# A change to a kernel

A Trainium2 kernel in Tile. Each change is traced through the code before it is run; then its result is given, and at the end why.

## The inputs

From the reference program:

~~~python
D_MODEL = 1024
BATCH = 1
SEQ = 1024
DEPTH = 1
D_MIX = D_MODEL
D_RWKV = D_MIX // 2
D_CONV = D_MIX - D_RWKV
HEAD_DIM = 64
N_RWKV_HEADS = D_RWKV // HEAD_DIM
N_CONV_GROUPS = D_CONV // HEAD_DIM
W_LORA = 32
A_LORA = 32
V_LORA = 32
G_LORA = 96
CONV_WIDTH = 31
FFN_CONV_WIDTH = 3
D_FF = 2816
GLU_COLS = 2 * D_CONV
RWKV_COLS = 3 * D_RWKV + W_LORA + A_LORA + G_LORA
COLS_FIRST = GLU_COLS + RWKV_COLS
COLS_REST = COLS_FIRST + V_LORA
RMS_EPS = 1e-6
LN_EPS = 1e-5
GN_EPS = 64e-5
kernel_name = "rwkv7_conformer_hymba_convffn_trunk"
_drawn_inputs = setup_inputs
def setup_inputs(seed: int = 0) -> dict:
    key = jax.random.key(seed)
    ks = iter(jax.random.split(key, 40))
    f32 = jnp.float32
    def nrm(shape, scale):
        return jax.random.normal(next(ks), shape, f32) * scale
    def unif(shape, lo, hi):
        return jax.random.uniform(next(ks), shape, f32, lo, hi)
    L, Lr = DEPTH, DEPTH - 1
    return {
        "x": nrm((BATCH, SEQ, D_MODEL), 1.0),
        "w_in_first": nrm((D_MODEL, COLS_FIRST), D_MODEL ** -0.5),
        "mu_first": unif((RWKV_COLS,), 0.0, 1.0),
        "w_in_rest": nrm((Lr, D_MODEL, COLS_REST), D_MODEL ** -0.5),
        "mu_rest": unif((Lr, RWKV_COLS + V_LORA), 0.0, 1.0),
        "vres_v0": nrm((Lr, D_RWKV), 0.5),
        "vres_up": nrm((Lr, V_LORA, D_RWKV), 0.1),
        "decay_w0": unif((L, D_RWKV), -6.0, 1.0),
        "decay_up": nrm((L, W_LORA, D_RWKV), 0.1),
        "iclr_a0": nrm((L, D_RWKV), 0.5),
        "iclr_up": nrm((L, A_LORA, D_RWKV), 0.1),
        "gate_up": nrm((L, G_LORA, D_RWKV), G_LORA ** -0.5),
        "k_k": 0.85 + nrm((L, D_RWKV), 0.05),
        "k_a": 1.0 + nrm((L, D_RWKV), 0.05),
        "r_k": nrm((L, N_RWKV_HEADS, HEAD_DIM), 0.1),
        "lnx_g": 1.0 + nrm((L, D_RWKV), 0.05),
        "lnx_b": nrm((L, D_RWKV), 0.01),
        "cconv_w": nrm((L, CONV_WIDTH, D_CONV), CONV_WIDTH ** -0.5),
        "cconv_b": nrm((L, D_CONV), 0.01),
        "cln_g": 1.0 + nrm((L, D_CONV), 0.05),
        "cln_b": nrm((L, D_CONV), 0.01),
        "w_out": nrm((L, D_MIX, D_MODEL), D_MIX ** -0.5),
        "norm_pre_mix": 1.0 + nrm((L, D_MODEL), 0.05),
        "norm_post_mix": 1.0 + nrm((L, D_MODEL), 0.05),
        "norm_pre_ffn": 1.0 + nrm((L, D_MODEL), 0.05),
        "norm_post_ffn": 1.0 + nrm((L, D_MODEL), 0.05),
        "ffn_up": nrm((L, D_MODEL, 2 * D_FF), D_MODEL ** -0.5),
        "ffn_conv_w": nrm((L, FFN_CONV_WIDTH, 2 * D_FF), FFN_CONV_WIDTH ** -0.5),
        "ffn_conv_b": nrm((L, 2 * D_FF), 0.01),
        "ffn_down": nrm((L, D_FF, D_MODEL), D_FF ** -0.5),
    }
def setup_inputs(seed=0):
    import zlib
    import numpy as np
    out = dict(_drawn_inputs(seed))
    spreads = {}
    factors = {'decay_up': 3.732, 'lnx_b': 8.0, 'cconv_b': 4.803, 'cln_b': 8.0, 'ffn_conv_b': 7.022}
    for name, (base, spread) in spreads.items():
        noise = np.random.default_rng([zlib.crc32(name.encode()), seed]).standard_normal(out[name].shape)
        drawn = base * np.exp(spread * noise) if base else spread * noise
        out[name] = __import__('jax').numpy.asarray(drawn.astype(out[name].dtype))
    for name, factor in factors.items():
        out[name] = (out[name] * factor).astype(out[name].dtype)
    return out
~~~

## The kernel

This version passes the check below. Parts that the changes do not touch are left out, as marked.

~~~python
import math
from contextlib import ExitStack, contextmanager
from itertools import islice
from types import SimpleNamespace
import numpy as np
import concourse.bacc as bacc
import concourse.bass as bass
import concourse.mybir as mybir
import concourse.tile as tile
from concourse.bass_utils import run_bass_kernel_spmd
F32 = mybir.dt.float32
F32R = mybir.dt.float32r
BF16 = mybir.dt.bfloat16
AF = mybir.ActivationFunctionType
ALU = mybir.AluOpType
AX = mybir.AxisListType
PSUM = bass.MemoryType.PSUM
DRAM = bass.MemoryType.DRAM
P = 128
SEQ = 1024
D = 1024
KT = D // P
HALF = 512
QUARTER = 256
CH = 64
NCH = QUARTER // CH
NH = 8
D_RWKV = 512
D_CONV = 512
W_LORA = 32
A_LORA = 32
G_LORA = 96
CONV_W = 31
D_FF = 2816
FT = D_FF // P
GLU = 2 * D_CONV
RMS_EPS = 1e-6
LN_EPS = 1e-5
GN_EPS = 64e-5
DECAY = math.exp(-0.5)
BUFS = {"v": 2, "gd": 1, "pt": 4, "kk": 1, "l8": 5, "ca": 6, "ck": 5, "r": 2,
        "bvg": 2, "mixr": 1, "co": 5, "po": 2, "c": 4, "t2": 2}
EARLY, EVERY = 8, 3
PRIO = {"first": -1000, "top": 500, "rwkv": 1000, "norm": 200000, "conv": 300000, "proj": 400000}
PARAMS = [
    ("mu_r", 4), ("mu_k", 4), ("mu_v", 4), ("mu_wa", 1), ("mu_g", 1),
    ("k_k", 4), ("k_a", 4), ("r_k", 4), ("lnx_g", 4), ("lnx_b", 4),
    ("w0", 4), ("a0", 4), ("cb", 4), ("cln_g", 4), ("cln_b", 4),
    ("pre_mix", 8), ("pre_ffn", 8), ("cw", 4 * CONV_W),
    ("fw", 3 * 2 * FT), ("fb", 2 * FT),
]
POFF = {}
_o = 0
# ... lines 54 to 56 left out
NPAR = _o
CONSTS = [("ident", 128), ("blk", 128), ("mask", 65), ("scan", 256)]
COFF = {}
# ... lines 60 to 63 left out
NCONST = _o
def constants():
    c = np.zeros((P, NCONST), np.float32)
    def put(name, v):
        c[:, COFF[name][0]:COFF[name][1]] = v
    i = np.arange(P)
    put("ident", np.eye(P))
    put("blk", (i[:, None] // 64) == (i[None, :] // 64))
    put("mask", (i[:, None] % CH) <= np.arange(-1, CH)[None, :])
    put("scan", (np.arange(QUARTER) % CH != 0)[None, :])
    return c
class Trunk:
    def __init__(self, ctx, tc, a):
        self.ctx, self.tc, self.nc, self.a = ctx, tc, tc.nc, a
        self.at = dict(PRIO)
        self.n = 0
    def nm(self, s):
        self.n += 1
        return f"{s}_{self.n}"
    @contextmanager
    def stream(self, name):
        old, self.tc.cur_priority = self.tc.cur_priority, self.at[name]
        yield
        self.at[name], self.tc.cur_priority = self.tc.cur_priority, old
    def bank(self, tag="pb"):
        return self.psum.tile([P, 512], F32, tag=tag, bufs=self.banks[tag], name=self.nm(tag))
    def tl(self, tag, shape, dt=F32):
        return self.mix.tile(shape, dt, tag=tag, bufs=BUFS[tag], name=self.nm(tag))
    def par(self, name, j, n=P):
        c = POFF[name] + j
        return self.params[:n, c:c + 1]
    def con(self, name):
        return self.const[:, COFF[name][0]:COFF[name][1]]
    def mm(self, out, lhsT, rhs, start=True, stop=True, skip=False):
        return self.nc.tensor.matmul(out, lhsT, rhs, start=start, stop=stop, skip_group_check=skip)
    def after(self, i, first):
        self.tc.add_manual_dep(
            i.ins, first.ins.name,
            mybir.DependencyInfo(mybir.DependencyClass.NoSync, mybir.DependencyReason.DATA),
            reason="the bank's first matmul clears it")
    def transpose(self, out, in_, n=P):
        self.nc.tensor.transpose(out, in_, self.con("ident")[:n, :n])
    def rstd(self, out, ssum, scale, eps, tag="var"):
        n = out.shape[1]
        v = self.small.tile([P, 8], F32, tag=tag, bufs=2, name=self.nm("var"))
        self.nc.vector.tensor_scalar(v[:, :n], ssum, scale, eps, ALU.mult, ALU.add)
        self.nc.gpsimd.tensor_tensor(out, v[:, :n], self.mhalf[:, :n], ALU.pow)
    def split(self, hi, lo, src, pool=False):
        eng = self.nc.gpsimd if pool else self.nc.vector
        return self.nc.scalar.copy(hi, src), eng.tensor_tensor(lo, src, hi.bitcast(F32), ALU.subtract)
    def weight(self, src, shape, held=False):
        with self.tc.high_priority():
            raw = self.wp.tile(shape, F32, tag="wr", bufs=3, name=self.nm("wr"))
            self.nc.sync.dma_start(raw, src)
            if held:
                hi, lo = (self.hp.tile(shape, F32R, tag="h", name=self.nm("w")) for _ in range(2))
            else:
                hi, lo = (self.wp.tile(shape, F32R, tag=t, bufs=2, name=self.nm(t)) for t in ("wh", "wl"))
            self.split(hi, lo, raw, True)
        return hi, lo
    def setup(self):
        nc, tc, ctx, a = self.nc, self.tc, self.ctx, self.a
        pool = lambda name, **kw: ctx.enter_context(tc.tile_pool(name=name, bufs=1, **kw))
        self.cp = pool("const")
        self.small = ctx.enter_context(tc.tile_pool(name="small", bufs=4))
        self.wp = ctx.enter_context(tc.tile_pool(name="wp", bufs=1))
        self.hp = ctx.enter_context(tc.tile_pool(name="hp", bufs=2 * KT))
# ... lines 131 to 133 left out
        self.params = cp.tile([P, NPAR], F32, name="params")
        self.const = cp.tile([P, NCONST], F32, name="const")
# ... lines 136 to 139 left out
        self.mhalf = cp.tile([P, 8], F32, name="mhalf")
        nc.gpsimd.memset(self.mhalf, -0.5)
        self.mixd = self.dp.tile([SEQ, D], F32, name="mixd")
        self.x1d = self.dp.tile([SEQ, D], F32, name="x1d")
        self.ssq = cp.tile([P, 8, 4], F32, name="ssq")
        self.ecarry = cp.tile([P, 2, EARLY, 2], F32, name="ecarry")
    def setup_mixer(self, ctx):
        nc, tc, a = self.nc, self.tc, self.a
        pool = lambda name, bufs=1: ctx.enter_context(tc.tile_pool(name=name, bufs=bufs))
        cp = pool("mconst")
        self.mix = pool("mix")
        self.psum = ctx.enter_context(tc.tile_pool(name="psum", bufs=1, space=PSUM))
        self.banks = {"pb": 2, "pc": 1, "pe": 2}
        self.xs = [self.psum.tile([P, 512], F32, name=f"xs{g}") for g in range(2)]
        self.wa = cp.tile([P, HALF], F32, name="wa")
        self.dw = cp.tile([P, 16 + 1024], F32, name="dw")
        nc.gpsimd.memset(self.dw[0:64, 528:1040], 0.0)
        self.Y = self.psum.tile([P, 512], F32, name="Y")
        self.lora = cp.tile([P, 2, D_RWKV], F32, name="lora")
        nc.sync.dma_start(self.lora, a["lora"])
        n = POFF["k_k"]
        self.omu = cp.tile([P, n], F32, name="omu")
        nc.vector.tensor_scalar(self.omu, self.params[:, :n], -1.0, 1.0, ALU.mult, ALU.add)
        self.hw0 = cp.tile([P, 8], F32, name="hw0")
        nc.vector.tensor_scalar(self.hw0, self.params[:, POFF["w0"]:POFF["w0"] + 8], 0.5, None, ALU.mult)
        self.ka = cp.tile([P, 8], F32, name="ka")
# ... lines 166 to 170 left out
        self.carry = cp.tile([P, n], F32, name="carry")
        self.ccarry = cp.tile([P, 4, CONV_W - 1], F32, name="ccarry")
    def channels(self, rows, gname, hs, toks, tags=("pn",), diags=None):
        nc = self.nc
        n = len(rows) * P
# ... lines 176 to 192 left out
    def pairs(self, what):
        return [tuple(self.hp.tile([P, HALF], F32R, tag="h", name=self.nm(what)) for _ in range(2))
                for _ in range(KT)]
    def load_rows(self, h, rows):
        for t, row in enumerate(rows):
            rs = slice(h * HALF + t * P, h * HALF + (t + 1) * P)
            for j in range(2):
                self.nc.sync.dma_start(row[j], self.a["x"][rs, j * 512:(j + 1) * 512])
    def norm_rows(self, rows):
        nc = self.nc
        for t, row in enumerate(rows):
            ss = self.small.tile([P, 4], F32, tag="ss", name=self.nm("ss"))
            if t % 2:
                bs = self.small.tile([P, 4, 6], F32, tag="gn", bufs=3, name=self.nm("bs"))[:, 0:2]
# ... lines 207 to 217 left out
            nc.vector.tensor_scalar(row[1], row[1], ss[:, 3:4], None, ALU.mult)
    def project(self, src, m, hs):
        ps = self.bank()
        for j in range(2):
            wh, wl = self.weight(src[j], [P, 4, m])
            for kk in range(4):
                hi, lo = hs[4 * j + kk]
                first, last = j == 0 and kk == 0, j == 1 and kk == 3
                self.mm(ps[:m], wh[:, kk], hi, start=first, stop=False)
                self.mm(ps[:m], wh[:, kk], lo, start=False, stop=False)
                self.mm(ps[:m], wl[:, kk], hi, start=False, stop=last)
        return ps
    def shift(self, ps, out, mu, h, n=P):
        nc = self.nc
        m = self.params[:n, mu:mu + 1]
        with self.tc.high_priority():
            nc.scalar.activation(out, ps[:n], AF.Copy, scale=self.omu[:n, mu:mu + 1])
            if h == 1:
                nc.vector.scalar_tensor_tensor(
                    out[:, 0:1], self.carry[:n, mu:mu + 1], m, out[:, 0:1], ALU.mult, ALU.add)
            else:
                nc.vector.tensor_copy(self.carry[:n, mu:mu + 1], ps[:n, HALF - 1:HALF])
            nc.vector.scalar_tensor_tensor(
                out[:, 1:], ps[:n, :HALF - 1], m, out[:, 1:], ALU.mult, ALU.add)
    def wa_in(self, h, hs, st):
        nc = self.nc
        ps = self.project(self.a["w_wa"], 64, hs)
        wa = self.wa[0:64]
        self.shift(ps, wa, POFF["mu_wa"], h, 64)
        nc.scalar.activation(wa[:W_LORA], wa[:W_LORA], AF.Tanh)
        st["wa"] = wa
    def gate_in(self, h, hs, st):
        nc = self.nc
        ps = self.project(self.a["w_g"], G_LORA, hs)
        g = self.tl("gd", [G_LORA, HALF])
        self.shift(ps, g, POFF["mu_g"], h, G_LORA)
        nc.scalar.activation(g, g, AF.Tanh, scale=0.5)
        nc.vector.tensor_scalar(g, g, 0.5, 0.5, ALU.mult, ALU.add)
        st["g"] = g
    def rkv_in(self, h, hs, st, name):
        name, pp = name
        j = "rkv".index(name)
        if name == "v":
            t = self.tl("v", [P, 2, HALF])
        else:
            t = self.row("row", 4).rearrange("p (l t) -> p l t", l=2)
        for l in range(2):
            i = 4 * j + 2 * pp + l
            self.shift(self.project(self.a["w_in"][i], P, hs), t[:, l], POFF["mu_r"] + i, h)
        st[name, pp] = t
    def glu_in(self, h, hs, st, i):
        nc, a = self.nc, self.a
        ps2 = self.project(a["w_in"][16 + i], P, hs)
        c = self.tl("c", [P, CONV_W - 1 + HALF])
        with self.tc.high_priority():
            nc.scalar.activation(c[:, CONV_W - 1:], ps2, AF.Tanh, scale=0.5)
        ps1 = self.project(a["w_in"][12 + i], P, hs)
        if h == 0:
            nc.gpsimd.memset(c[:, :CONV_W - 1], 0.0)
        else:
            nc.gpsimd.tensor_copy(c[:, :CONV_W - 1], self.ccarry[:, i])
        with self.tc.high_priority():
            nc.vector.scalar_tensor_tensor(c[:, CONV_W - 1:], c[:, CONV_W - 1:], 1.0, ps1, ALU.add, ALU.mult)
        if h == 0:
            nc.gpsimd.tensor_copy(self.ccarry[:, i], c[:, HALF:])
        st["c", i] = c
    def conv(self, st, i):
        nc = self.nc
        c, co, acc = st["c", i], self.tl("co", [P, HALF]), self.bank("pc")
        st["co", i] = co
        w = lambda j: self.par("cw", i * CONV_W + j)
        nc.scalar.activation(acc, c[:, :HALF], AF.Identity, scale=w(0), bias=self.par("cb", i))
        for j in range(1, CONV_W):
            out = co if j == CONV_W - 1 else acc
            nc.vector.scalar_tensor_tensor(out, c[:, j:j + HALF], w(j), acc, ALU.mult, ALU.add)
    def conv_norm(self, st):
        nc = self.nc
        co = [st["co", i] for i in range(4)]
        for t in range(4):
            sl = slice(t * P, (t + 1) * P)
            ps = self.bank("pe")
            for i in range(4):
                self.transpose(ps[:, i * P:(i + 1) * P], co[i][:, sl])
            bs = self.small.tile([P, 6], F32, tag="cs", name=self.nm("bs"))
            nc.vector.bn_stats(bs, ps)
            mv = self.small.tile([P, 4], F32, tag="cs", name=self.nm("mv"))
            nc.vector.bn_aggr(mv[:, 0:2], bs)
            self.rstd(mv[:, 2:3], mv[:, 1:2], 1.0, LN_EPS, "cv")
            xn = self.tl("t2", [P, D_CONV])
            nc.vector.tensor_scalar(xn, ps, mv[:, 0:1], mv[:, 2:3], ALU.subtract, ALU.mult)
            ps = self.bank("pe")
            for i in range(4):
                self.transpose(ps[:, i * P:(i + 1) * P], xn[:, i * P:(i + 1) * P])
            for i in range(4):
                nc.scalar.activation(co[i][:, sl], ps[:, i * P:(i + 1) * P], AF.Silu,
                                     bias=self.par("cln_b", i), scale=self.par("cln_g", i))
    def elementwise(self, q, st):
        nc = self.nc
        off = (q % 2) * QUARTER
        tok = slice(off, off + QUARTER)
        w3 = lambda t: t.rearrange("p l (c t) -> p l c t", c=NCH)
        flat = lambda t: t.rearrange("p l t -> p (l t)")
        temp = lambda: self.tl("pt", [P, 2, QUARTER])
        halves = [slice(l * QUARTER, (l + 1) * QUARTER) for l in range(2)]
        w = SimpleNamespace(off=off, st=st, GD=[], bon=[], R=[], CA=[], CK=[], bv=[])
        w.GE = self.small.tile([P, NCH, NH], F32, tag="GE", bufs=2, name=self.nm("GE"))
        w.AR, w.BK = (self.tl("l8", [P, 4, NCH, 2, CH]) for _ in range(2))
        kk4 = self.tl("kk", [P, 4, QUARTER])
        for pp in range(2):
            k, kk = st["k", pp][:, :, tok], kk4[:, 2 * pp:2 * pp + 2]
            ss = self.bank("pe")
            for l in range(2):
                nc.scalar.activation(kk[:, l], k[:, l], AF.Square, scale=self.par("k_k", 2 * pp + l))
            self.mm(ss, self.con("blk"), flat(kk))
            nc.vector.tensor_scalar(flat(kk), ss, 1e-24, None, ALU.max)
        nc.scalar.activation(kk4, kk4, AF.Ln)
        nc.scalar.activation(kk4, kk4, AF.Exp, scale=-0.5)
        for pp in range(2):
            r, k = (st[n, pp][:, :, tok] for n in "rk")
            ar, bk = w.AR[:, 2 * pp:2 * pp + 2], w.BK[:, 2 * pp:2 * pp + 2]
            kk, sg, aa, e = kk4[:, 2 * pp:2 * pp + 2], temp(), temp(), temp()
            wf, av = self.bank("pe"), self.bank("pe")
            for l in range(2):
                p = 2 * pp + l
                cs = slice(p * P, (p + 1) * P)
                so = halves[l]
                self.mm(wf[:, so], self.lora[:W_LORA, 0, cs], st["wa"][:W_LORA, tok])
                self.mm(av[:, so], self.lora[W_LORA:64, 0, cs], st["wa"][W_LORA:, tok])
                nc.scalar.activation(sg[:, l], wf[:, so], AF.Tanh, bias=self.hw0[:, p:p + 1], scale=0.5)
                nc.scalar.activation(aa[:, l], av[:, so], AF.Tanh, bias=self.hw0[:, 4 + p:5 + p], scale=0.5)
            nc.vector.tensor_scalar(flat(sg), flat(sg), 1.0, None, ALU.add)
            for l in range(2):
                nc.vector.tensor_tensor_scan(sg[:, l], self.con("scan"), sg[:, l], 0.0, ALU.mult, ALU.add)
# ... lines 351 to 357 left out
            gd = self.small.tile([P, 2 * NCH], F32, tag="gd", bufs=4, name=self.nm("gd"))
# ... lines 359 to 377 left out
    def scores(self, w, j):
        nc = self.nc
        AR, BK = w.AR, w.BK
# ... lines 381 to 384 left out
        for c in (2 * j, 2 * j + 1):
            CA = self.tl("ca", [P, NH, CH])
# ... lines 387 to 397 left out
    def keys(self, w):
# ... lines 399 to 403 left out
        for c in range(NCH):
# ... lines 405 to 407 left out
            CK = self.tl("ck", [P, NH, CH])
            w.CK.append(CK)
            nc.scalar.copy(CK, ps.rearrange("p (h t) -> p h t", h=NH))
        w.RT = RT = self.tl("l8", [P, NCH * NH, CH])
        nc.gpsimd.memset(RT[32:64, :, 0:32], 0.0)
        rv = RT.rearrange("p (c q d) t -> p d q c t", c=NCH, q=4)
        for hd in range(2):
# ... lines 415 to 417 left out
    def bonus(self, w):
        nc = self.nc
        st, off = w.st, w.off
        for j in range(2):
# ... lines 422 to 425 left out
            for pp in range(2):
                nc.vector.tensor_tensor(b[:, 2 * pp:2 * pp + 2],
                                        bo[:, pp * 256:(pp + 1) * 256].rearrange("p (l t) -> p l t", l=2),
                                        st["v", pp][:, :, off + j * P:off + (j + 1) * P], ALU.mult)
            w.bv.append(b)
    def inverses(self, w):
# ... lines 432 to 442 left out
        for j in range(1, 15):
            n = 15 - j
            tmp = self.small.tile([P, 56], F32, tag="sub", bufs=1, name=self.nm("sub"))
# ... lines 446 to 449 left out
    def merge(self, w):
        nc = self.nc
        Lq, RT = w.L, w.RT
        up = self.dw[64:128, 528:1040].rearrange("p (u j) -> p u j", j=16)
        for g in range(2):
            gs = slice(32 * g, 32 * g + 32)
            nc.vector.transpose(up[gs].rearrange("p u j -> p j u"),
                                self.dw[gs, 16:1040].rearrange("p (i j) -> p j i", j=32)[:, 0:16])
            for e in range(2):
                o = 16 * (1 - e)
                c = 32 * g + 16 * e
                w.mark = nc.vector.transpose(
                    RT[gs, :, c:c + 16].rearrange("p u i -> p i u"),
                    self.dw[64 * e + 32 * g:64 * e + 32 * g + 32, o:o + 512].rearrange("p (i j) -> p i j", i=16))
        ps, yp = self.bank("pe"), self.bank("pe")
        U = NCH * NH
        for u in range(U):
            for g in range(2):
                gs = slice(32 * g, 32 * g + 32)
                self.mm(ps[gs, u * 16:(u + 1) * 16], Lq[64 + 32 * g:96 + 32 * g, u, gs], up[gs, u])
        xv = self.dw[0:64, 0:512]
        nc.scalar.copy(xv, ps[0:64])
        for u in range(U):
            for g in range(2):
                gs = slice(32 * g, 32 * g + 32)
                self.mm(yp[32 * g:32 * g + 16, u * 16:(u + 1) * 16], xv[gs, u * 16:(u + 1) * 16],
                        RT[gs, u, 32 * g + 16:32 * g + 32])
        for g in range(2):
            rows = slice(32 * g, 32 * g + 16)
            nc.scalar.copy(RT[rows, :, 32 * g + 16:32 * g + 32], yp[rows].rearrange("p (u j) -> p u j", j=16))
        for b in range(2):
            tp = self.bank("pe")
            us = slice(16 * b, 16 * b + 16)
            for u in range(16):
                self.transpose(tp[0:32, u * 32:(u + 1) * 32], RT[0:32, 16 * b + u, 0:32], 32)
            nc.scalar.copy(Lq[64:96, us, 0:32], tp[0:32].rearrange("p (u j) -> p u j", j=32))
        lv = Lq.rearrange("p (c q d) t -> p d q c t", c=NCH, q=4)
        heads = lambda t: t.rearrange("p (u t) -> p u t", u=8)
        for c in range(NCH):
            tm = heads(self.dw[32:64, 256 * (c % 2):256 * (c % 2) + 256])
            ps = self.xs[c % 2]
            us = slice(8 * c, 8 * c + 8)
            for u in range(8):
                g = 8 * c + u
                self.mm(ps[32:64, u * 32:(u + 1) * 32], Lq[64:96, g, 32:64], Lq[64:96, g, 0:32])
            nc.scalar.copy(tm, heads(ps[32:64, 0:256]))
            for u in range(8):
                self.mm(ps[0:32, u * 32:(u + 1) * 32], tm[:, u], RT[32:64, 8 * c + u, 32:64])
            nc.scalar.copy(RT[0:32, us, 32:64], heads(ps[0:32, 0:256]))
            if c % 2:
                cs = slice(c - 1, c + 1)
                for hd in range(2):
                    nc.scalar.copy(lv[64:128, hd, :, cs], w.AR[64 * hd:64 * hd + 64, :, cs, 0])
    def values(self, w, c):
        R = w.R[c]
        for g in range(2):
            ps = self.xs[g][0:64, 256:512]
            for l in range(2):
                self.transpose(ps[:, l * P:(l + 1) * P],
                               w.st["v", g][:, l, w.off + c * CH:w.off + (c + 1) * CH])
            self.nc.scalar.copy(R[0:64, 4 * g:4 * g + 4], ps.rearrange("p (h t) -> p h t", h=4))
    def recurrence(self, w, c, mixr, last):
        nc = self.nc
        Lq, RT, R, CA, CK, Y = w.L, w.RT, w.R[c], w.CA[c], w.CK[c], self.Y
        yr = slice(64 * (c % 2), 64 * (c % 2) + 64)
        heads = lambda t: t.rearrange("p (h t) -> p h t", t=CH)
        if not last:
            nxt = self.tl("r", [P, NH, CH])
            if c == NCH - 1:
                self.R = nxt
            else:
                w.R.append(nxt)
        first = None
        for g in range(2):
            hs = range(4 * g, 4 * g + 4)
            gs = slice(4 * g, 4 * g + 4)
            xs = self.xs[g]
            o = lambda h, b=0: slice(b + (h % 4) * CH, b + (h % 4 + 1) * CH)
            for h in hs:
                self.mm(xs[0:64, o(h)], Lq[:, c * NH + h], R[:, h])
            for h in hs:
                i = self.mm(Y[yr, h * CH:(h + 1) * CH], RT[64:128, c * NH + h], R[64:128, h],
                            start=first is None, stop=False, skip=True)
                if first is None:
                    first = i
                else:
                    self.after(i, first)
            XG = self.small.tile([P, 4, CH], F32, tag="XG", bufs=2, name=self.nm("XG"))
            nc.scalar.copy(XG[0:64], heads(xs[0:64, 0:256]))
            if not last:
                nc.gpsimd.tensor_tensor(XG[64:128], R[64:128, gs],
                                        w.GE[64:128, c, gs].unsqueeze(2).broadcast_to([64, 4, CH]), ALU.mult)
            for h in hs:
                self.mm(xs[64:128, o(h)], RT[0:64, c * NH + h], XG[0:64, h % 4])
            nc.scalar.copy(R[64:128, gs], heads(xs[64:128, 0:256]))
            if not last:
                for h in hs:
                    self.mm(xs[64:128, o(h, 256)], CK[:, h], R[:, h])
                nc.vector.tensor_tensor(nxt[64:128, gs], heads(xs[64:128, 256:512]), XG[64:128], ALU.add)
            for h in hs:
                self.mm(Y[yr, h * CH:(h + 1) * CH], CA[:, h], R[:, h], start=False, stop=True, skip=True)
        if c % 2:
            o = w.off + (c - 1) * CH
            nc.scalar.copy(mixr[:, :, o:o + P], Y.rearrange("p (a t) -> p a t", a=4))
    def finish(self, w, j, mixr):
        nc = self.nc
        ts = slice(w.off + j * P, w.off + (j + 1) * P)
        ms = mixr[:, :, ts]
        y = ms.rearrange("p a (b t) -> p a b t", b=2)
        y2 = self.bank("pe").rearrange("p (a b t) -> p a b t", a=4, b=2)
        s = self.small.tile([P, 3, 4, 2], F32, tag="gn", name=self.nm("gn"), bufs=3)
        bc = lambda t: t.unsqueeze(3).broadcast_to([P, 4, 2, CH])
        f8 = lambda t: t.rearrange("p a b -> p (a b)")
        nc.vector.tensor_reduce(s[:, 0], y, AX.X, ALU.add)
        nc.vector.tensor_scalar(s[:, 0], s[:, 0], -1.0 / CH, None, ALU.mult)
        nc.vector.tensor_tensor(y, y, bc(s[:, 0]), ALU.add)
        nc.scalar.activation(y2, y, AF.Square)
        nc.vector.tensor_reduce(s[:, 1], y2, AX.X, ALU.add)
        self.rstd(f8(s[:, 2]), f8(s[:, 1]), 1.0 / CH, GN_EPS, "gv")
        nc.vector.tensor_tensor(y, y, bc(s[:, 2]), ALU.mult)
        ps, gp = self.bank("pe"), self.bank("pe")
        for p in range(4):
            o = slice(p * P, (p + 1) * P)
            self.transpose(ps[:, o], ms[:, p])
        for p in range(4):
            o = slice(p * P, (p + 1) * P)
            self.mm(gp[:, o], self.lora[:G_LORA, 1, o], w.st["g"][:, ts])
        for p in range(4):
            nc.scalar.activation(ms[:, p], ps[:, p * P:(p + 1) * P], AF.Identity,
                                 bias=self.par("lnx_b", p), scale=self.par("lnx_g", p))
        nc.vector.tensor_tensor(ms, ms, w.bv[j], ALU.add)
        nc.vector.tensor_tensor(ms, ms, gp.rearrange("p (a t) -> p a t", a=4), ALU.mult)
    def w_out(self, h, mixr, co):
        nc = self.nc
        if h == 0:
            acts = self.pairs("m")
        else:
            acts = []
            for _ in range(2):
                two = [self.tl("l8", [P, 4, HALF], F32R) for _ in range(2)]
                acts += [tuple(b[:, k] for b in two) for k in range(4)]
        for k in range(KT):
            self.split(*acts[k], mixr[:, k] if k < 4 else co[k - 4])
        def evac(ch, pss, post):
            for b, ps in enumerate(pss):
                o = self.tl("t2", [P, 512])
                junk = self.small.tile([P, 256], BF16, tag="jk", bufs=1, name=self.nm("jk"))
                with self.tc.high_priority():
                    nc.vector.tensor_tensor(
                        o.rearrange("p (t c) -> p t c", t=2), ps.rearrange("p (t c) -> p t c", t=2),
                        post.unsqueeze(1).broadcast_to([P, 2, 256]), ALU.mult)
                    for t in range(2):
                        tt = 4 * h + 2 * b + t
                        c = slice(t * 256, (t + 1) * 256)
                        nc.scalar.activation(junk, ps[:, c], AF.Square, accum_out=self.ssq[:, tt, ch:ch + 1])
                r = h * HALF + b * 256
                nc.sync.dma_start(
                    self.mixd[r:r + 256, ch * 256:(ch + 1) * 256].rearrange("(t p) c -> p t c", t=2),
                    o.rearrange("p (t c) -> p t c", t=2))
        for ch in range(4):
            post = self.tl("po", [P, 256])
            nc.sync.dma_start(post, self.a["post_mix"][:, ch * 256:(ch + 1) * 256].broadcast_to([P, 256]))
            pss = [self.bank(), self.bank()]
            first = [None, None]
            for k2 in range(KT // 2):
                wh, wl = self.weight(self.a["w_out"][ch, k2], [P, 2, 256])
                for t in range(4):
                    for kk in range(2):
                        k = 2 * k2 + kk
                        hi, lo = acts[k]
                        s = slice(t * P, (t + 1) * P)
                        out = pss[t // 2][:, (t % 2) * 256:(t % 2 + 1) * 256]
                        start = k == 0 and t % 2 == 0
                        i = self.mm(out, hi[:, s], wh[:, kk], start=start, stop=False, skip=True)
                        if start:
                            first = i
                        elif k == 0 and kk == 0:
                            self.after(i, first)
                        self.mm(out, hi[:, s], wl[:, kk], start=False, stop=False, skip=True)
                        self.mm(out, lo[:, s], wh[:, kk], start=False, stop=k == KT - 1, skip=True)
            evac(ch, pss, post)
    def setup_ffn(self, ctx):
        nc, tc = self.nc, self.tc
        pool = lambda name, bufs=1: ctx.enter_context(tc.tile_pool(name=name, bufs=bufs))
        cp = pool("fconst")
        self.psum = ctx.enter_context(tc.tile_pool(name="psum2", bufs=1, space=PSUM))
# ... lines 636 to 639 left out
        self.post_ffn = cp.tile([P, D], F32, name="post_ffn")
        nc.sync.dma_start(self.post_ffn, self.a["post_ffn"].broadcast_to([P, D]))
        self.fcarry = cp.tile([P, 2, FT, 2], F32, name="fcarry")
        self.fss = cp.tile([P, 8, 2], F32, name="fss")
    def row(self, tag, n):
        return (self.rowp if tag == "row" else self.nrowp).tile([P, D], F32, tag=tag, bufs=n, name=self.nm(tag))
    def norm_ffn(self, h, row, piece, hs, ahead=2, tags=("pn",), dg=None):
        nc = self.nc
        rows, diags = [], []
        cut = lambda c: slice(c * 512, (c + 1) * 512)
        def channels(tp):
            if not tp:
                hs.extend(self.pairs("f"))
            ts = slice(2 * tp, 2 * tp + 2)
            self.channels(rows[ts], "pre_ffn", hs, slice(tp * 256, (tp + 1) * 256), tags, diags[ts] or None)
        r = self.small.tile([P, 8], F32, tag="nr", bufs=1, name=self.nm("nr"))
        sf = self.small.tile([P, 4, 4], F32, tag="sf", bufs=1, name=self.nm("sf"))
        nc.vector.tensor_reduce(r[:, 0:4], self.ssq[:, 4 * h:4 * h + 4], AX.X, ALU.add)
        self.rstd(r[:, 4:8], r[:, 0:4], 1.0 / D, RMS_EPS)
        for t in range(4):
            if t == ahead:
                channels(0)
            tt = 4 * h + t
            rs = slice(tt * P, (tt + 1) * P)
            x, s = row(), sf[:, t]
            nc.sync.dma_start(x, self.a["x"][rs])
            for c in range(2):
                m = piece()
                nc.sync.dma_start(m, self.mixd[rs, cut(c)])
                nc.vector.scalar_tensor_tensor(x[:, cut(c)], m, r[:, 4 + t:5 + t], x[:, cut(c)], ALU.mult, ALU.add)
                nc.scalar.activation(m, x[:, cut(c)], AF.Square, accum_out=s[:, c:c + 1])
            nc.sync.dma_start(self.x1d[rs], x)
            nc.vector.tensor_tensor(s[:, 2:3], s[:, 0:1], s[:, 1:2], ALU.add)
            self.rstd(s[:, 3:4], s[:, 2:3], 1.0 / D, RMS_EPS)
            if dg is None:
                nc.scalar.activation(x, x, AF.Copy, scale=s[:, 3:4])
            else:
                nc.vector.tensor_scalar(dg[:, t], self.con("ident"), s[:, 3:4], None, ALU.mult)
                diags.append(dg[:, t])
            rows.append((x[:, :512], x[:, 512:]))
            yield
        channels(1)
    def ffn_pair(self, h, hs, i, temp, out=None):
        nc = self.nc
        accs = []
# ... lines 685 to 705 left out
    def act_pair(self, src):
        hi = self.ap.tile([P, HALF], F32R, tag="act", name=self.nm("ahi"))
        lo = self.ap.tile([P, HALF], F32R, tag="act", name=self.nm("alo"))
        return (hi, lo), self.split(hi, lo, src)
    def ffn_up(self, h, hs, side, every, early=()):
        temp = lambda: self.f2p.tile([P, HALF], F32, tag="f2", name=self.nm("acc"))
        acts = [self.act_pair(e)[0] for e in early]
        for i in range(len(early), FT):
            pair, marks = self.act_pair(self.ffn_pair(h, hs, i, temp))
            acts.append(pair)
            if (i - len(early)) % every == every - 1:
                with self.tc.issue_after(marks[0].ins), self.tc.issue_after(marks[1].ins):
                    next(side, None)
        return acts
    def ffn_out(self, tt, f, x):
        nc = self.nc
        rs = slice(tt * P, (tt + 1) * P)
        s = self.small.tile([P, 2], F32, tag="ss", name=self.nm("ss"))
        nc.vector.tensor_tensor(s[:, 0:1], self.fss[:, tt, 0:1], self.fss[:, tt, 1:2], ALU.add)
        self.rstd(s[:, 1:2], s[:, 0:1], 1.0 / D, RMS_EPS)
        for c in range(2):
            cs = slice(c * 512, (c + 1) * 512)
            nc.vector.scalar_tensor_tensor(x[:, cs], f[:, cs], s[:, 1:2], x[:, cs], ALU.mult, ALU.add)
            nc.sync.dma_start(self.a["out"][rs, cs], x[:, cs])
    def ffn_down(self, h, acts, out):
        nc = self.nc
        rows = [None] * 4
        def evac(t, ch, ps):
            tt = 4 * h + t
            if ch == 0:
                rows[t] = self.row("row", 4), self.row("nrow", 4)
                nc.sync.dma_start(rows[t][1], self.x1d[tt * P:(tt + 1) * P])
            f, x = rows[t]
            cs = slice(ch * 512, (ch + 1) * 512)
            junk = self.f2p.tile([P, 512], F32, tag="f2", name=self.nm("junk"))
            with self.tc.high_priority():
                nc.scalar.activation(junk, ps, AF.Square, accum_out=self.fss[:, tt, ch:ch + 1])
                nc.vector.tensor_tensor(f[:, cs], ps, self.post_ffn[:, cs], ALU.mult)
                if ch:
                    out(tt, f, x)
        def mms(ps, k, t, wh, wl):
            hi, lo = acts[k]
            s = slice(t * P, (t + 1) * P)
            self.mm(ps, hi[:, s], wh, start=k == 0, stop=False)
            self.mm(ps, hi[:, s], wl, start=False, stop=False)
            self.mm(ps, lo[:, s], wh, start=False, stop=k == FT - 1)
        for ch in range(2):
# ... lines 753 to 763 left out
    def run(self):
        self.setup()
        sts = [{}, {}]
# ... lines 767 to 769 left out
        with ExitStack() as ctx:
            self.setup_ffn(ctx)
            h1 = []
            norm = self.norm_ffn(1, lambda: self.row("nrow", 4),
                                 lambda: self.f2p.tile([P, HALF], F32, tag="f2", name=self.nm("m")), h1, 3)
# ... lines 775 to 777 left out
            self.ffn_down(0, acts, lambda *a: outs.append(a))
            acts = self.ffn_up(1, h1, (self.ffn_out(*a) for a in outs), 2)
            self.ffn_down(1, acts, self.ffn_out)
    def mixer(self, sts):
        nc, tc = self.nc, self.tc
        W = [None] * 4
        mixes = [None] * 2
        def project(h, hs, names):
            with self.stream("proj"):
                for n in names.split():
                    if n == "w":
                        self.wa_in(h, hs, sts[h])
                    elif n == "g":
                        self.gate_in(h, hs, sts[h])
                    elif n[0] == "u":
                        self.glu_in(h, hs, sts[h], int(n[1]))
                    else:
                        self.rkv_in(h, hs, sts[h], (n[0], int(n[1])))
        def elementwise(q):
            with self.stream("rwkv"):
                W[q] = self.elementwise(q, sts[q // 2])
        def chunk(q, c):
            with self.stream("rwkv"):
                if c == 0:
                    W[q].R.append(self.R)
                self.values(W[q], c)
                self.recurrence(W[q], c, mixes[q // 2], q == 3 and c == NCH - 1)
        def step(fn, q, *args):
            if q < 4:
                with self.stream("rwkv"):
                    fn(W[q], *args)
        def prepare(q):
            c = lambda i: chunk(q - 1, i) if q else None
            f = lambda i: step(self.finish, q - 1, i, mixes[(q - 1) // 2]) if q else None
            c(0)
            step(self.scores, q, 0)
            step(self.scores, q, 1)
            c(1)
            step(self.inverses, q)
            c(2)
            f(0)
            c(3)
            step(self.keys, q)
            f(1)
            if q != 2:
                step(self.bonus, q)
        def conv(h, i, behind=None):
            with ExitStack() as gate, self.stream("conv"):
                if behind is not None:
                    gate.enter_context(tc.issue_after(behind.ins))
                self.conv(sts[h], i)
        def conv_norm(h):
            with self.stream("conv"):
                self.conv_norm(sts[h])
        def channels(rows, hs):
            with self.stream("norm"):
                self.channels(rows, "pre_mix", hs, slice(0, HALF), ("pe", "pb", "pb"))
        cut = lambda t: (t[:, :512], t[:, 512:])
        with self.stream("norm"):
            two = [self.tl("l8", [P, 2, D]) for _ in range(2)]
            rows = [cut(two[t // 2][:, t % 2]) for t in range(4)]
            with self.stream("first"):
                self.load_rows(0, rows)
            self.norm_rows(rows)
        hs = self.pairs("h")
        channels(rows, hs)
        self.R = self.tl("r", [P, NH, CH])
        nc.vector.memset(self.R[64:128], 0.0)
        project(0, hs, "k0 w k1 r0 r1")
        with self.stream("norm"):
            two = self.tl("mixr", [P, 2, D])
            rows = [cut(two[:, t]) for t in range(2)]
            rows += [tuple(self.tl(n, [P, 512]) for _ in range(2)) for n in ("ck", "co")]
            self.load_rows(1, rows)
            with tc.issue_after(self.mark_hi.ins), tc.issue_after(self.mark_lo.ins):
                self.norm_rows(rows)
        elementwise(0)
        project(0, hs, "v0 v1 g")
        prepare(0)
        step(self.merge, 0)
        elementwise(1)
        project(0, hs, "u0 u1")
        conv(0, 0)
        conv(0, 1, W[0].mark)
        project(0, hs, "u2 u3")
        hs = self.pairs("h")
        channels(rows, hs)
        mixes[0] = self.tl("mixr", [P, 4, HALF])
        prepare(1)
        project(1, hs, "k0 k1 w r0 r1")
        step(self.merge, 1)
        elementwise(2)
        conv(0, 2, W[1].mark)
        conv(0, 3, W[1].mark)
        conv_norm(0)
        project(1, hs, "u0 u1 u2 u3")
        prepare(2)
        project(1, hs, "v0 v1 g")
        step(self.bonus, 2)
        step(self.merge, 2)
        elementwise(3)
        conv(1, 0)
        conv(1, 1)
        with self.stream("proj"):
            self.w_out(0, mixes[0], [sts[0]["co", i] for i in range(4)])
        mixes[1] = self.tl("mixr", [P, 4, HALF])
        prepare(3)
        step(self.merge, 3)
        with self.stream("top"):
            h0 = []
            dg = self.tl("kk", [P, 4, QUARTER]).rearrange("p a (b t) -> p (a b) t", b=2)
            list(self.norm_ffn(0, lambda: self.row("row", 4), lambda: self.tl("pt", [P, HALF]), h0, 2,
                               ("pe", "pb", "pb"), dg))
        conv(1, 2, W[3].mark)
        conv(1, 3, self.mark_hi)
        conv_norm(1)
        early = []
        with self.stream("proj"):
            for i in range(0, EARLY, 2):
                two = self.row("row", 4)
                for l in range(2):
                    early.append(self.ffn_pair(0, h0, i + l, lambda: self.tl("pt", [P, HALF]),
                                               two[:, l * HALF:(l + 1) * HALF]))
        prepare(4)
        with self.stream("proj"):
            self.w_out(1, mixes[1], [sts[1]["co", i] for i in range(4)])
        return h0, early
def pack(ins):
    f = lambda n: np.asarray(ins[n], np.float32)
    out = {}
    out["x"] = f("x").reshape(SEQ, D)
    w = f("w_in_first")
    def kmajor(cols):
        m = cols.shape[1]
        return np.ascontiguousarray(cols.reshape(2, 4, P, m).transpose(0, 2, 1, 3))
    q0 = GLU
    starts = [q0 + i * P for i in range(12)] + [i * P for i in range(8)]
    out["w_in"] = np.stack([kmajor(w[:, s:s + P]) for s in starts])
    o3 = q0 + 3 * D_RWKV
    out["w_wa"] = kmajor(w[:, o3:o3 + W_LORA + A_LORA])
    out["w_g"] = kmajor(w[:, o3 + W_LORA + A_LORA:])
    lora = np.zeros((P, 2, D_RWKV), np.float32)
    lora[:W_LORA, 0] = f("decay_up")[0]
    lora[W_LORA:W_LORA + A_LORA, 0] = f("iclr_up")[0]
    lora[:G_LORA, 1] = f("gate_up")[0]
    out["lora"] = lora
    def rows(m, nk):
        return np.ascontiguousarray(m.reshape(nk, P, 2, 512).transpose(2, 0, 1, 3))
    out["w_out"] = np.ascontiguousarray(
        f("w_out")[0].reshape(KT // 2, 2, P, 4, 256).transpose(3, 0, 2, 1, 4))
    out["ffn_down"] = rows(f("ffn_down")[0], FT)
    up = f("ffn_up")[0]
    out["ffn_up"] = np.ascontiguousarray(up.reshape(2, 4, P, 2 * FT, P).transpose(3, 0, 2, 1, 4))
    mu = f("mu_first")
    def pad(v):
        r = np.zeros(P, np.float32)
        r[:v.size] = v
        return r
    o = 3 * D_RWKV
    vals = {
        "mu_r": mu[:512], "mu_k": mu[512:1024], "mu_v": mu[1024:1536],
        "mu_wa": pad(mu[o:o + 64]), "mu_g": pad(mu[o + 64:]),
        "k_k": f("k_k")[0], "k_a": f("k_a")[0], "r_k": f("r_k")[0].reshape(-1),
        "lnx_g": f("lnx_g")[0], "lnx_b": f("lnx_b")[0], "w0": f("decay_w0")[0], "a0": f("iclr_a0")[0],
        "cb": f("cconv_b")[0], "cln_g": f("cln_g")[0], "cln_b": f("cln_b")[0],
        "pre_mix": f("norm_pre_mix")[0], "pre_ffn": f("norm_pre_ffn")[0],
        "cw": f("cconv_w")[0].reshape(CONV_W, 4, P).transpose(1, 0, 2).reshape(-1),
        "fw": f("ffn_conv_w")[0].reshape(-1), "fb": f("ffn_conv_b")[0],
    }
    out["params"] = np.ascontiguousarray(
        np.concatenate([vals[n].reshape(c, P) for n, c in PARAMS]).T)
    out["consts"] = constants()
    out["post_mix"] = f("norm_post_mix")
    out["post_ffn"] = f("norm_post_ffn")
    return out
def build(nc, arrays):
    a = {n: nc.dram_tensor(n, v.shape, F32, kind="ExternalInput").ap() for n, v in arrays.items()}
    a["out"] = nc.dram_tensor("out", (SEQ, D), F32, kind="ExternalOutput").ap()
    with tile.TileContext(nc, schedule_with_timeline_sim=True) as tc, ExitStack() as ctx:
        Trunk(ctx, tc, a).run()
def kernel(**inputs):
    arrays = pack(inputs)
    nc = bacc.Bacc("TRN2", target_bir_lowering=False, num_devices=1)
    build(nc, arrays)
    res = run_bass_kernel_spmd(nc, [arrays], core_ids=[0])
    return np.asarray(res.results[0]["out"]).reshape(np.shape(inputs["x"]))
~~~

## The check

Each version is built for the chip and then run in the instruction-level simulator with its race detector on. The run must end, and the outputs must be finite and agree with the reference within bounds. A version can fail by a data race, a semaphore race, a deadlock, NaN or inf, wrong values, a read of memory that it has not written, or a refusal by the build. The simulator fills memory that was never written with NaN and refuses most reads of bytes that still belong to an earlier tile. Tile gives a tile its slot at its first write; tiles of one tag take their slots in the order in which the code first writes them, while other ready work may be reordered; a deadlock over slots is found when the kernel is built. The race detector takes semaphore waits and drains, with what follows from them, as order. Queue order serves between TensorE's matmuls and transposes, except in the row-tile case below; on another engine it does not order a compute instruction's write after an earlier compute instruction's read, whatever the distance. It also counts as data races, when nothing orders them, two engines on one PSUM bank and 32-partition quadrant, reads included; two matmuls from different row tiles of one tiling mode into one bank and quadrant; and two Pool instructions in which different Q7 cores both read or both write the same 16 partitions, the cores being counted from each operand's start partition. A wait on an engine's compute instruction covers its earlier compute instructions. Most reads of SBUF or PSUM bytes last written under another tensor's name are refused, padding included.

## Change 1, to the kernel above

~~~diff
--- before.py
+++ after.py
@@ -38,10 +38,10 @@
 LN_EPS = 1e-5
 GN_EPS = 64e-5
 DECAY = math.exp(-0.5)
-BUFS = {"v": 2, "gd": 1, "pt": 4, "kk": 1, "l8": 5, "ca": 6, "ck": 5, "r": 2,
-        "bvg": 2, "mixr": 1, "co": 5, "po": 2, "c": 4, "t2": 2}
+BUFS = {"v": 2, "gd": 1, "pt": 4, "kk": 1, "l8": 5, "ca": 7, "ck": 7, "r": 2,
+        "bvg": 2, "mixr": 1, "co": 4, "po": 1, "c": 3, "t2": 2}
 EARLY, EVERY = 8, 3
-PRIO = {"first": -1000, "top": 500, "rwkv": 1000, "norm": 200000, "conv": 300000, "proj": 400000}
+PRIO = {"first": -1000, "top": 100000, "rwkv": 1000, "norm": 200000, "conv": 300000, "proj": 400000}
 PARAMS = [
     ("mu_r", 4), ("mu_k", 4), ("mu_v", 4), ("mu_wa", 1), ("mu_g", 1),
     ("k_k", 4), ("k_a", 4), ("r_k", 4), ("lnx_g", 4), ("lnx_b", 4),
@@ -295,7 +295,7 @@
         co = [st["co", i] for i in range(4)]
         for t in range(4):
             sl = slice(t * P, (t + 1) * P)
-            ps = self.bank("pe")
+            ps = self.bank("pc")
             for i in range(4):
                 self.transpose(ps[:, i * P:(i + 1) * P], co[i][:, sl])
             bs = self.small.tile([P, 6], F32, tag="cs", name=self.nm("bs"))
@@ -305,11 +305,11 @@
             self.rstd(mv[:, 2:3], mv[:, 1:2], 1.0, LN_EPS, "cv")
             xn = self.tl("t2", [P, D_CONV])
             nc.vector.tensor_scalar(xn, ps, mv[:, 0:1], mv[:, 2:3], ALU.subtract, ALU.mult)
-            ps = self.bank("pe")
+            ps = self.bank("pc")
             for i in range(4):
                 self.transpose(ps[:, i * P:(i + 1) * P], xn[:, i * P:(i + 1) * P])
             for i in range(4):
-                nc.scalar.activation(co[i][:, sl], ps[:, i * P:(i + 1) * P], AF.Silu,
+                st["normed"] = nc.scalar.activation(co[i][:, sl], ps[:, i * P:(i + 1) * P], AF.Silu,
                                      bias=self.par("cln_b", i), scale=self.par("cln_g", i))
     def elementwise(self, q, st):
         nc = self.nc
@@ -487,7 +487,7 @@
         heads = lambda t: t.rearrange("p (u t) -> p u t", u=8)
         for c in range(NCH):
             tm = heads(self.dw[32:64, 256 * (c % 2):256 * (c % 2) + 256])
-            ps = self.xs[c % 2]
+            ps = self.bank("pe")
             us = slice(8 * c, 8 * c + 8)
             for u in range(8):
                 g = 8 * c + u
@@ -499,7 +499,7 @@
             if c % 2:
                 cs = slice(c - 1, c + 1)
                 for hd in range(2):
-                    nc.scalar.copy(lv[64:128, hd, :, cs], w.AR[64 * hd:64 * hd + 64, :, cs, 0])
+                    w.merged = nc.scalar.copy(lv[64:128, hd, :, cs], w.AR[64 * hd:64 * hd + 64, :, cs, 0])
     def values(self, w, c):
         R = w.R[c]
         for g in range(2):
@@ -579,7 +579,7 @@
                                  bias=self.par("lnx_b", p), scale=self.par("lnx_g", p))
         nc.vector.tensor_tensor(ms, ms, w.bv[j], ALU.add)
         nc.vector.tensor_tensor(ms, ms, gp.rearrange("p (a t) -> p a t", a=4), ALU.mult)
-    def w_out(self, h, mixr, co):
+    def w_out(self, h, mixr, co, behind=None):
         nc = self.nc
         if h == 0:
             acts = self.pairs("m")
@@ -588,8 +588,11 @@
             for _ in range(2):
                 two = [self.tl("l8", [P, 4, HALF], F32R) for _ in range(2)]
                 acts += [tuple(b[:, k] for b in two) for k in range(4)]
-        for k in range(KT):
-            self.split(*acts[k], mixr[:, k] if k < 4 else co[k - 4])
+        with ExitStack() as gate:
+            if behind is not None:
+                gate.enter_context(self.tc.issue_after(behind.ins))
+            for k in range(KT):
+                self.split(*acts[k], mixr[:, k] if k < 4 else co[k - 4])
         def evac(ch, pss, post):
             for b, ps in enumerate(pss):
                 o = self.tl("t2", [P, 512])
@@ -870,16 +873,17 @@
         conv(0, 2, W[1].mark)
         conv(0, 3, W[1].mark)
         conv_norm(0)
-        project(1, hs, "u0 u1 u2 u3")
+        project(1, hs, "u0 u1")
         prepare(2)
         project(1, hs, "v0 v1 g")
         step(self.bonus, 2)
         step(self.merge, 2)
         elementwise(3)
-        conv(1, 0)
-        conv(1, 1)
+        conv(1, 0, sts[0]["normed"])
+        conv(1, 1, sts[0]["normed"])
         with self.stream("proj"):
             self.w_out(0, mixes[0], [sts[0]["co", i] for i in range(4)])
+        project(1, hs, "u2 u3")
         mixes[1] = self.tl("mixr", [P, 4, HALF])
         prepare(3)
         step(self.merge, 3)
@@ -900,7 +904,7 @@
                                                two[:, l * HALF:(l + 1) * HALF]))
         prepare(4)
         with self.stream("proj"):
-            self.w_out(1, mixes[1], [sts[1]["co", i] for i in range(4)])
+            self.w_out(1, mixes[1], [sts[1]["co", i] for i in range(4)], W[3].merged)
         return h0, early
 def pack(ins):
     f = lambda n: np.asarray(ins[n], np.float32)
~~~

### Trace

1. Hunks in the diff's order.
 - `BUFS`: `ca` 6 to 7, `ck` 5 to 7, `co` 5 to 4, `po` 2 to 1, `c` 4 to 3. `PRIO["top"]`: 500 to 100000.
 - `conv_norm`: both PSUM tiles move from tag `pe` (2 banks) to `pc` (1 bank). The Silu activation is kept in `st["normed"]`.
 - `merge`: the last loop's `ps` moves from `self.xs[c % 2]` to `self.bank("pe")`. The copy into `lv` is kept as `w.merged`.
 - `w_out`: new argument `behind`, and the splits are traced inside `issue_after`.
 - `mixer`: half 1's `u2 u3` moves from before `prepare(2)` to after `w_out(0)`. `conv(1, 0)` and `conv(1, 1)` are gated by `sts[0]["normed"]`. `w_out(1)` is gated by `W[3].merged`.

2. Space. Per partition: `co` loses 2048 B, `po` loses 1024 B, `c` loses (30 + 512) * 4 = 2168 B, padded to 2176 B, `ca` gains 2048 B, and `ck` gains 4096 B. The net is +896 B. The total cannot be formed, since setup and other parts are left out. PSUM still has pb 2, pc 1, pe 2, xs 2, Y 1 = 8 banks.

3. `po` with one slot. Does `post` for ch = 1 block anything? It is first written by a DMA after both `evac` multiplies of ch = 0 have read the old tile. Those wait for the matmuls of ch = 0, which need `post` of no later ch. The step closes on `evac(ch, pss, post)` at the end of each trip.

4. `conv_norm` on `pc`. For t = 0, the four transposes write tile A. `bn_stats(bs, ps)` and `tensor_scalar(xn, ps, ...)` read it, then A is released. Tile B is written by transposes of `xn` and read by four activations. Nothing after B's first write reads A, so one slot is enough. The tile before A is `acc` of `conv(0, 3)`, whose last read is the j = 30 instruction that writes `co`. `A` reads that `co` anyway, so no cycle arises.

5. `merge` on `pe`. For each c, rows 32:64 are written by matmuls and copied to `tm`. Rows 0:32 are then written by matmuls that read `tm`, and copied to `RT`. Both row ranges are written before they are read: `ps[32:64, 0:256]` and `ps[0:32, 0:256]` each get u = 0..7 at 32 columns. The two matmul groups sit in different quadrants, and the copy to `tm` stands between them through data. No read of unwritten bytes appears.

6. Gates. `sts[0]["normed"]` is a ScalarE instruction created in `conv_norm(0)`, traced before `conv(1, 0)`. The gate binds the ScalarE activation that seeds `acc`. In code order the `pc` tiles already run conv_norm(0) first, so the gate adds no backward edge. `W[3].merged` is set at c = 1 and c = 3 of `step(self.merge, 3)`, before `w_out(1)`. Its final value is the last copy, and it does not depend on `w_out(1)`.

7. Tag `c` with three slots. The tiles in order are (0,0), (0,1), (0,2), (0,3), (1,0), (1,1), (1,2), (1,3). Tile (0,3) needs `conv(0, 0)` finished, which needs only its own `c`, the `pc` bank and a `co` slot. Tile (1,0) needs `conv(0, 1)`, (1,1) needs `conv(0, 2)`, (1,2) needs `conv(0, 3)`, and (1,3) needs `conv(1, 0)`.

8. Tag `co` with four slots. The tiles are x-row, x-row, (0,0), (0,1), (0,2), (0,3), (1,0), and so on. The x-rows are released by half 1's `channels(rows, hs)`, whose new `hs` tiles need half 0's projections finished, `u3` included. `u3` needs `conv(0, 0)`, which has the third `co` slot free. The first half therefore has no cycle. Tile (1,0) is the seventh. (0,2) and (0,3) take the x-rows' slots, so it needs co (0,0) released. That tile's last reader is the split in `w_out(0)`: `self.split(*acts[k], ... co[k - 4])` at k = 4. So `conv(1, 0)` now waits for `w_out(0)`'s splits.

9. What do `w_out(0)`'s splits need? With h == 0, `acts = self.pairs("m")` asks for 8 * 2 = 16 tiles of tag `h`. The pool is `tc.tile_pool(name="hp", bufs=2 * KT)`, that is 16 slots. All 16 hold half 1's `hs`, from `hs = self.pairs("h")` before `channels(rows, hs)`. Each is released after its last accessor.

10. Who is the last accessor of half 1's `hs`? In the old code it was `project(1, hs, "v0 v1 g")`, before `w_out(0)`. Now it is `project(1, hs, "u2 u3")`, after it. `project` reads `hs[4 * j + kk]` for j = 0..1 and kk = 0..3, both `hi` and `lo`, so all 16 tiles stay live until `u3`'s last projection. The first "m" tile cannot get a slot before that.

11. Can `u2 u3` simply be scheduled ahead of `w_out(0)`, being ready work? `project` begins with `ps = self.bank()`, tag `pb`, two slots. `w_out(0)` takes `pss = [self.bank(), self.bank()]` for four values of ch, eight `pb` tiles, written in the code ahead of `u2`'s tile. Tiles of one tag are first written in code order, so `u2`'s first matmul must follow `w_out(0)`'s `pb` writes. Those are `self.mm(out, hi[:, s], wh[:, kk], ...)` with `hi` from the "m" tiles. The cycle is: "m" tile, needs half 1's `hs` released; needs the `u2 u3` matmuls; need a `pb` tile after `w_out(0)`'s; need the "m" tile. The weight tags `wr`, `wh` and `wl` impose the same order. Priorities cannot break it, since both requests share the stream "proj" and the tag order holds in any case.

12. A second cycle stands independently. `u3`'s `c` tile (1,3) needs `conv(1, 0)` (step 7), which needs `co` (0,0) released by `w_out(0)`'s split (step 8). The split needs an `h` slot from half 1's `hs` (step 9), released only after `u3` (step 10). Even with a free order in `pb`, this loop would remain.

13. Does any left-out line cut it? The `hp` pool line, `pairs`, `project`, `w_out` and all of `mixer` are printed. Missing parts of `elementwise`, `scores` and others could only add requests; they cannot release `hs` early.

14. Remaining places. `PRIO["top"]` = 100000 shifts only the ready order. `ca` and `ck` grow, which loosens waits. In `w_out(1)`, the `l8` splits gated by `merged` follow `merge(3)`, which does not need them.

15. Weighing. Two cycles over slots appear, both certain on every schedule, and such a cycle is found at build time, before any race or value could show. The forecast is a deadlock reported by the build, at `w_out(0)`'s tiles of tag `h` against `project(1, hs, "u2 u3")`.

Verdict before the run: it deadlocks (chance of passing: 3 in 100).

### Result

The version deadlocked.

~~~text
DeadlockException: Deadlock detected!
Tile po_717_4586 (needed by I-4587, InstDMACopy from kernel.py::614) is waiting for a slot of tag 'po' of pool 'mix' (bufs=1); all of that tag's slots are held by po_698_4450.
Tile m_682_4418 (needed by I-4434, InstTensorCopy from kernel.py::113) is waiting for a slot of tag 'h' of pool 'hp' (bufs=16); all of that tag's slots are held by h_314_1831, h_315_1832, h_316_1833, h_317_1834, h_318_1835, h_319_1836, h_320_1837, h_321_1838, h_322_1839, h_323_1840, h_324_1841, h_325_1842, h_326_1843, h_327_1844, h_328_1845, h_329_1846.
Tile pc_681_4386 (needed by I-4387, InstActivation from kernel.py::289) is waiting for a slot of tag 'pc' of pool 'psum' (bufs=1); all of that tag's slots are held by pc_679_4353.
Tile wh_708_4516 (needed by I-4518, InstTensorCopy from kernel.py::113) is waiting for a slot of tag 'wh' of pool 'wp' (bufs=2); all of that tag's slots are held by wh_702_4456, wh_705_4486.
Tile wr_723_4620 (needed by I-4621, InstDMACopy from kernel.py::117) is waiting for a slot of tag 'wr' of pool 'wp' (bufs=3); all of that tag's slots are held by wr_707_4514, wr_710_4544, wr_720_4590.
Tile co_678_4352 (needed by I-4384, InstTensorScalarPtr from kernel.py::292) is waiting for a slot of tag 'co' of pool 'mix' (bufs=4); all of that tag's slots are held by co_280_1607, co_282_1640, co_494_3051, co_496_3084.
Tile l8_857_5547 (needed by I-5548, InstMemset from kernel.py::412) is waiting for a slot of tag 'l8' of pool 'mix' (bufs=5); all of that tag's slots are held by l8_555_3422, l8_604_3761, l8_661_4267, l8_662_4268, l8_808_5208.
Tile mixr_804_5150 (needed by I-5326, InstTensorCopy from kernel.py::553) is waiting for a slot of tag 'mixr' of pool 'mix' (bufs=1); all of that tag's slots are held by mixr_338_1903.
If the tiles on a line above must be live at the same time, raise bufs= for their tag or give some of them another tag.
  line 965, in kernel: build(nc, arrays)
[cut]
~~~

## Trying a fix

Steps 9 to 12 found it: m_682 waits on tag `h`, held by h_314 to h_329; co_678 waits on four held `co` tiles. A repair needs `u2 u3` traced before `w_out(0)` and a fifth `co` slot, freeing `conv(1, 0)`; `ck` 6 pays for it.

~~~diff
--- before.py
+++ after.py
@@ -39,6 +39,6 @@
 GN_EPS = 64e-5
 DECAY = math.exp(-0.5)
-BUFS = {"v": 2, "gd": 1, "pt": 4, "kk": 1, "l8": 5, "ca": 7, "ck": 7, "r": 2,
-        "bvg": 2, "mixr": 1, "co": 4, "po": 1, "c": 3, "t2": 2}
+BUFS = {"v": 2, "gd": 1, "pt": 4, "kk": 1, "l8": 5, "ca": 7, "ck": 6, "r": 2,
+        "bvg": 2, "mixr": 1, "co": 5, "po": 1, "c": 3, "t2": 2}
 EARLY, EVERY = 8, 3
 PRIO = {"first": -1000, "top": 100000, "rwkv": 1000, "norm": 200000, "conv": 300000, "proj": 400000}
@@ -882,7 +882,7 @@
         conv(1, 0, sts[0]["normed"])
         conv(1, 1, sts[0]["normed"])
+        project(1, hs, "u2 u3")
         with self.stream("proj"):
             self.w_out(0, mixes[0], [sts[0]["co", i] for i in range(4)])
-        project(1, hs, "u2 u3")
         mixes[1] = self.tl("mixr", [P, 4, HALF])
         prepare(3)
~~~

`conv(1, 0)` takes the second x-row's `co` slot and frees its `c` tile for (1,3). So `u3` ends, half 1's `hs` go, and the splits of `w_out(0)` run; `conv(1, 1)` waits for them but holds nothing they need. The `mix` total stays that of the failing version, 896 B above the first kernel. Whether the moved PSUM tiles race was hidden by the deadlock; a pass is likelier than not. Chance of passing: 77 in 100.

The patched version passed the check.

The run confirms that the patch cures the deadlock; the patched version was not run on a chip. No run tested the hunks apart. "Steps 9 to 12 found it" is too wide: step 12 is false. "A repair needs" is too strong for "a fifth `co` slot": by the code, the reorder alone frees `hs`. The patch gives up `u2 u3` behind `w_out(0)`, `co` at 4 and the seventh `ck` slot.

## Why change 1 failed

The deciding rule is the check's own: tiles of one tag are first written in code order. A reader that is needed to free slots of tag `h` must therefore not stand behind the stage that asks for those slots, where another tag, here `pb`, puts it after that stage. Before the change the order in `mixer` protected these lines: `project(1, hs, "u0 u1 u2 u3")` and `project(1, hs, "v0 v1 g")` both stood ahead of `w_out(0)`.

On a chip. The build stops while the instructions are being ordered, so no program exists and nothing reaches a chip.

The trace in hindsight. The trace's forecast was right. Steps 9 to 11 decided it, and the message confirms step 9 by name; it also shows the wait of step 8.

Step 12 is false, and with it the count of two cycles in step 15. `u3`'s matmuls read `hs` and write two `pb` banks; only the evacuation of those banks needs the `c` tile. With a free order in `pb` and in the weight tags that step 11 names, both projections could finish and release `hs` while the `c` tile still waited, so the loop through `c` does not stand by itself.

The same holds in the patched order, where `u2 u3` come behind `v0 v1 g`. After `u3`'s matmuls nothing else reads `hs`, and the splits of `w_out(0)` need no `pb` bank. The fifth `co` slot lets `conv(1, 0)` run ahead of those splits, which the cure does not need.

The patched version keeps `po` at 1, `c` at 3 and the gate on `sts[0]["normed"]`, which agrees with steps 3, 6 and 7. The deadlock does not rest on left-out lines; step 13 says why these could not release `hs`.

To carry over. When a projection or other reader is moved behind a stage that allocates from the same pool tag, list the last reader of every tile holding that tag's slots, and check whether that reader must itself follow the stage, through another tag's first-write order, through data or through a gate. When slot counts such as `c` and `co` shrink together, count which earlier tile each new one waits for, follow that wait to its end, and ask which instruction waits: a matmul may finish and release its inputs while the evacuation behind it still lacks a slot.
